# A change to a kernel

A Trainium2 kernel in raw Bass. Each change is traced through the code before it is run; then its result is given, and at the end why.

## The inputs

From the reference program:

~~~python
D_MODEL = 1024
BATCH = 1
SEQ = 256
DEPTH = 2
N_META = 16
N_HEADS = 16
N_KV_HEADS = 4
HEAD_DIM = 64
GROUP = N_HEADS // N_KV_HEADS
WINDOW = 128
BLOCK = 128
ATTN_SCALE = 1.0 / math.sqrt(HEAD_DIM)
Q_DIM = N_HEADS * HEAD_DIM
KV_DIM = N_KV_HEADS * HEAD_DIM
QKV_DIM = Q_DIM + 2 * KV_DIM
NEG_INF = -1e30
NUM_BUCKETS = 32
MAX_EXACT = NUM_BUCKETS // 2
MAX_DISTANCE = 128
RWKV_HEAD = 64
RWKV_HEADS = D_MODEL // RWKV_HEAD
D_DECAY_LORA = 64
D_AAA_LORA = 64
D_GATE_LORA = 160
GN_EPS = 64e-5
D_FF = int(round(8 * D_MODEL / 3 / 256)) * 256
N_EXPERTS = 8
TOP_K = 2
D_FF_EXPERT = 7 * D_MODEL // 2
ALPHA = (2 * DEPTH) ** 0.25
BETA = (8 * DEPTH) ** -0.25
LN_EPS = 1e-5
N_ATTN = (DEPTH + 1) // 2
N_RWKV = DEPTH // 2
kernel_name = "hybrid_swa_sink_rwkv7_moe_deepnorm"
~~~

The reference program's inputs, by name, type and shape:

~~~text
x: float32 [1, 256, 1024]
meta_tokens: float32 [16, 1024]
rel_bias: float32 [32, 16]
ln_mix_g: float32 [2, 1024]
ln_mix_b: float32 [2, 1024]
ln_ffn_g: float32 [2, 1024]
ln_ffn_b: float32 [2, 1024]
attn_w_qkv: float32 [1, 1024, 1536]
attn_b_qkv: float32 [1, 1536]
attn_sinks: float32 [1, 16]
attn_w_o: float32 [1, 1024, 1024]
rwkv_mu: float32 [1, 6, 1024]
rwkv_w0: float32 [1, 1024]
rwkv_w1: float32 [1, 1024, 64]
rwkv_w2: float32 [1, 64, 1024]
rwkv_a0: float32 [1, 1024]
rwkv_a1: float32 [1, 1024, 64]
rwkv_a2: float32 [1, 64, 1024]
rwkv_g1: float32 [1, 1024, 160]
rwkv_g2: float32 [1, 160, 1024]
rwkv_k_k: float32 [1, 1024]
rwkv_k_a: float32 [1, 1024]
rwkv_r_k: float32 [1, 16, 64]
rwkv_w_rkv: float32 [1, 3, 1024, 1024]
rwkv_lnx_g: float32 [1, 1024]
rwkv_lnx_b: float32 [1, 1024]
rwkv_w_o: float32 [1, 1024, 1024]
ffn_w_gu: float32 [1, 1024, 5632]
ffn_w_down: float32 [1, 2816, 1024]
moe_router: float32 [1, 1024, 8]
moe_w_gu: float32 [1, 8, 1024, 7168]
moe_w_down: float32 [1, 8, 3584, 1024]
~~~

## The kernel

This version passes the check below. Parts that the changes do not touch are left out, as marked.

~~~python
from contextlib import ExitStack
import numpy as np
import concourse.bass as bass
from concourse import mybir
from concourse.alu_op_type import AluOpType as ALU
F32, I32 = mybir.dt.float32, mybir.dt.int32
F32R = mybir.dt.float32r
ACT = mybir.ActivationFunctionType
AX = mybir.AxisListType
P = 128
D = 1024
# ... lines 12 to 17 stand in the diff
FT, FTE = D_FF // P, D_FFE // P
ALPHA = 4 ** 0.25
LN_EPS, GN_EPS = 1e-5, 64e-5
DECAY = float(np.exp(-0.5))
NEG = -1e30
TILES = 16
SLOTS = 7
SL_K, SL_V, SL_Q, SL_WO = 0, 1, 2, 6
SL_GU = SL_WO + 4
SL_DN = SL_GU + FT
SL_RKV = SL_DN + FT * KC // TILES
SL_O2 = SL_RKV + 12
SL_MOE = SL_O2 + 4
N_SLABS = SL_MOE
Q_TILES = [(0, 96, 96), (96, 96, 192), (192, 80, 224)]
KEYS = [[(0, 0, N_META), (1, N_META, 96)], [(0, 0, N_META), (1, N_META, 192)], [(0, 0, N_META), (1, 64, T)]]
KN_AT = [0, 97, 290]
KN_ALL = 515
KN_MAX = 225
V_TILES = [[(0, 96)], [(0, 128), (1, 64)], [(2, 128), (3, 96)]]
V_ROWS = [(2, 0, 0, 0, 16), (2, 16, 0, 64, 64), (2, 80, 1, 0, 48), (3, 0, 1, 48, 80), (3, 80, 4, 0, 16)]
UNITS = [(r // 2, 2 * s + r % 2) for s in range(4) for r in range(6)]
KEPT_K, KEPT_V = 4, 7
Q_MAX = 96
LINE = 2 * T - 1
CH = 64
N_CH = 1 + SEQ // CH
START = [0] + [N_META + CH * i for i in range(SEQ // CH)]
TEXT = slice(N_META, T)
LEVELS = [2, 4, 8, 16, 32]
VECS = ["g0", "b0", "g1", "b1", "g2", "b2", "g3", "b3", "mu_r", "mu_k", "mu_v", "mu_w", "mu_a", "mu_g",
        "w0", "a0", "k_k", "k_a", "r_k", "lnx_g", "lnx_b", "b_q"]
VCOL = {n: KC * i for i, n in enumerate(VECS)}
VCOL["b_k"] = KC * len(VECS)
N_VEC = KC * len(VECS) + 2
ON_SCALAR = ("um", "bk", "xm", "sam", "y")
ON_GPSIMD = ("otm", "ttm0", "ttm")
def recurrence_order():
    def halves(names, c, i=0):
        return [(x, c, i, g) for x in names for g in range(2)]
    parts = {}
    for c in range(N_CH):
        more = ["bk"] if c < N_CH - 1 else []
        parts["first", c] = (halves(["b_ra", "k_ra", "l_v"] + more, c),
                             halves(["b_ra", "k_ra", "ttm0", "ttm", "tm0", "tm", "vnat"] + more, c))
        for i in range(len(levels_of(c))):
            both = ("tu", "tut") if i < len(levels_of(c)) - 1 else ("tut",)
            parts["level", c, i] = (halves(["u"], c, i) + [(x, c, i, g) for g in range(2) for x in both],
                                    halves(["otm", "um", "t+"], c, i))
        parts["x", c] = halves(["x"], c), halves(["xm"], c)
        parts["sa", c] = halves(["sa"], c), halves(["sam"], c)
        parts["y", c] = halves(["y"], c), halves(["y"], c)
        for i in range(2):
            parts[f"bonus{i}", c] = [("bonus", c, i, 0)], [("bonus", c, i, 0)]
        parts["s", c] = halves(["s"], c), halves(["st0", "st"], c)
    order = [("first", 0)] + [("level", 0, i) for i in range(len(levels_of(0)))]
    for c in range(N_CH):
        state = [("x", c), ("sa", c)] + ([("y", c)] if c else []) + ([("s", c)] if c < N_CH - 1 else [])
        if c == N_CH - 1:
            state[1:1], state[3:3] = [("bonus0", c)], [("bonus1", c)]
        ahead = []
        if c + 1 < N_CH:
            ahead = [("first", c + 1)] + [("level", c + 1, i) for i in range(len(levels_of(c + 1)))]
        while state or ahead:
            if ahead:
                order.append(ahead.pop(0))
            if state:
                order.append(state.pop(0))
    pe = [x for part in order for x in parts[part][0]]
    steps = [x for part in order for x in parts[part][1]]
    counts = [{x: n + 1 for n, x in enumerate(y)} for y in
              (pe, [x for x in steps if x[0] not in ON_SCALAR + ON_GPSIMD],
               [x for x in steps if x[0] in ON_SCALAR], [x for x in steps if x[0] in ON_GPSIMD])]
    return order, *counts
def tokens_of(c):
    return CH if c else N_META
# ... lines 94 to 100 stand in the diff
R_BANK = [0, 1, 2, 3, 2, 3, 0, 1]
GROUP = 512
QUADS = 4
PIECE = 448
GROUPS = D_FFE // (QUADS * PIECE)
KT = PIECE // 32
OUT_PIECE = D // QUADS
BIG = 2 * QUADS * PIECE
PH = KC // 2
BIG_GU = 2 * GROUPS * PH
BIG_EXPERT = BIG_GU + D_FFE * D // P // BIG
N_BIG = EXPERTS * BIG_EXPERT
BIG_SLOTS = 8
IN_RING = [2, 3, 0, 1]
IN_ARENA, IN_ROWS = 3, 1
CAP = 96
TOKENS = T - N_META
TT = TOKENS // P
PASSES = -(-TOKENS // CAP)
HALF = EXPERTS // 2 * CAP
JOBS = 2 * KC
X_BANK = [4, 5, 0, 1, 2, 3, 6, 7]
RT_LOGITS, RT_SEL, RT_EXP, RT_POS, RT_FLAG, RT_GATES = 1, 8, 10, 11, 13, 19
GN_NORMED, GN_SUM, GN_ROOT = 9, 17, 18
def gn_scaled(k):
    return GN_ROOT + (1 if k == 0 else 2 * k)
def gn_out(k):
    return GN_ROOT + (2 * k + 3 if k < KC - 1 else 2 * KC)
LN_READY = 10
LAST_SCALED = 15
FRONT = 6
ARENA = 28800
SPARE = 2496
NORM_BANK = [4, 4, 0, 4]
BIG_SLOTS_AT, BIG_PUT, BIG_SCATTER = 0, 1, 1
BLK = 32
BLOCKS = CAP // BLK
MASKS = ["low2", "low2T", "upper_eq", "upper"] + [f"off{b}" for b in LEVELS] + ["eye64"]
def build(nc, A, OUT):
    ctx = ExitStack()
    with ctx:
        def sb(name, shape, dtype=F32):
            return ctx.enter_context(nc.sbuf_tensor(name, shape, dtype))
# ... lines 144 to 150 left out
        rstd = sb("rstd", [P, T])
# ... lines 152 to 156 left out
        wc = sb("wc", [P, KC, N_CH])
        flag = ctx.enter_context(nc.sbuf_tensor("flag", [P, 1], I32))
        with nc.sbuf_tensor("arena", [P, ARENA], F32) as arena, nc.sbuf_tensor("spare", [P, SPARE], F32) as spare:
# ... lines 160 to 165 left out
        PS = ctx.enter_context(nc.psum_tensor("PS", [P, 8, 512], F32))
        scratch = nc.dram_tensor("bias_lines", (HEADS, 2 * LINE), F32, kind="Internal").ap()
# ... lines 168 to 176 left out
        to_head = carve(len(MASKS) * CH, KC, 32, memory=spare)
        from_head = carve(len(MASKS) * CH + KC * 32, KC, P, memory=spare)
# ... lines 179 to 182 left out
        def by_group(x):
            return x.rearrange("p (j c) -> p j c", j=4)
# ... lines 185 to 193 left out
        bias = carve(4196, HEADS * KN_ALL)
# ... lines 195 to 200 left out
        rbias = carve(20132, HEADS)
        bv = carve(20148, 256)
        sinks = carve(20404, HEADS)
# ... lines 204 to 207 left out
        def bias_of(t):
            n = Q_TILES[t][2] + 1
            s = HEADS * KN_AT[t]
            return bias[:, s:s + HEADS * n].rearrange("p (h k) -> p h k", h=HEADS)
# ... lines 212 to 222 left out
        kk = carve(6528, KC, T)
# ... lines 224 to 243 left out
        um, otm, xm, sam, st, *vnat = slot
# ... lines 245 to 277 left out
        before = next_of(EXPERTS, EXPERTS)
# ... lines 279 to 300 left out
        stats, mean_var = rstd[:, 0:24].rearrange("p (t c) -> p t c", t=TT), rstd[:, 24:28].rearrange("p (t c) -> p t c", t=TT)
        off_mean, warm = rstd[:, 28:30], rstd[:, 30:31]
# ... lines 303 to 350 left out
        r_kept = sem("r_times_decay_kept")
        rk_steps, rk_set = sem("receptance_times_key"), sem("bonus_terms_set")
        pads = sem("pads_cleared")
        pre_dve, pre_act, pre_pe = sem("prep_vector_steps"), sem("prep_scalar_steps"), sem("prep_sums")
# ... lines 355 to 372 left out
        def moved(j, b, last=False):
            bank, at = out_at(b, last)
            return (y_rows[BLK * b:BLK * (b + 1), OUT_PIECE * j:OUT_PIECE * (j + 1)],
                    PS[BLK * j:BLK * (j + 1), bank, at:at + OUT_PIECE])
# ... lines 377 to 441 left out
        def _(pool):
            pool.dma_start(bv[0:1, :], A["b_v"]).then_inc(s_bv, 16)
            pool.dma_start(sinks[:, :], A["sinks"].broadcast_to([P, HEADS])).then_inc(s_sinks, 16)
# ... lines 445 to 449 left out
            pool.dma_start(scratch, line[0:HEADS, :])\
                .then_inc(s_line_out, 16)
            pool.wait_ge(s_line_out, 16)
            for t, (q0, qn, kn) in enumerate(Q_TILES):
                at = 1
                for s, k0, k1 in KEYS[t]:
                    src = bass.AP(tensor=scratch.tensor, offset=s * LINE + T - q0 - qn + k0,
                                  ap=[[1, qn], [2 * LINE, HEADS], [1, k1 - k0]])
# ... lines 458 to 467 left out
            pool.dma_start(to_head[:, :, :], A["to_head"]).then_inc(s_const, 16)
            pool.dma_start(from_head[:, :, :], A["from_head"]).then_inc(s_const, 16)
# ... lines 470 to 499 left out
            pool.wait_ge(r_kept, 8)
            pool.wait_ge(pre_dve, PRE["st"])
            order, PT, DV, AV, PV = recurrence_order()
            levels_done = []
            for part, c, *level in order:
# ... lines 505 to 519 left out
                elif part == "level":
# ... lines 521 to 527 left out
                elif part == "x" and c:
# ... lines 529 to 543 left out
        def _(pe):
# ... lines 545 to 576 left out
            def keep_clock(n, bank):
                for _ in range(n):
                    mm = pe.matmul(PS[:, bank, 0:P], same_head[:, :], ones_d[:, :], start=True, stop=True)
                return mm
            def layer_norm(l):
# ... lines 582 to 592 left out
                for k in range(KC):
                    pe.wait_ge(ln_act[l], k + 1)
                    for j in range(4):
                        mm = pe.matmul(PS[32 * j:32 * j + 32, 1, 0:n], ones_d[:, 0:32], by_group(sq[:, k, cols])[:, j, :],
# ... lines 597 to 601 left out
                for j in range(4):
                    mm = pe.matmul(PS[:, NORM_BANK[l] + j, 0:n], ones_d[32 * j:32 * j + 1, :], rstd[32 * j:32 * j + 1, 0:n],
# ... lines 604 to 608 left out
            for i in range(3):
                n = min(512, 2 * LINE - 512 * i)
                pe.matmul(PS[0:HEADS, i, 0:n], rbias[0:33, :], onehot[0:33, 512 * i:512 * i + n],
# ... lines 612 to 659 left out
            def transposes(u):
                t, m = UNITS[u]
                qn, parts = Q_TILES[t][1], V_TILES[t]
# ... lines 663 to 665 left out
                for p in range(2):
                    for i, (_, n) in enumerate(parts):
                        at = qn * (len(parts) * p + i)
# ... lines 669 to 671 left out
            def probs_times_values(w):
                t, m = UNITS[2 * w]
                qn, parts = Q_TILES[t][1], V_TILES[t]
# ... lines 675 to 679 left out
                for i, (tile, n) in enumerate(parts):
                    for p in range(2):
                        g = 2 * (m // 4) + p
                        out = PS[64 * p:64 * p + 64, 4 + w % 2, 0:2 * qn].rearrange("p (m q) -> p m q", m=2)
                        mm = pe.matmul(out, vn[0:n, tile, 64 * g:64 * g + 64], prT[0:n, w % 2, p, i, :, 0:qn],
                                       start=i == 0, stop=i == len(parts) - 1)
# ... lines 686 to 704 left out
            for u in range(len(UNITS)):
# ... lines 706 to 714 left out
                if s == 3:
# ... lines 716 to 720 left out
                    elif r == 4:
# ... lines 722 to 742 left out
                    products(2 * j + (SL_GU + f), (SL_GU + f) % 2, P,
                             [(KC * i + k, h_hi[:, k, :], h_lo[:, k, :], PS[:, 2 * f + i, 0:T], k == 0, k == KC - 1)
                              for k in range(KC) for i in range(2)], before=before)
            pe.wait_ge(gu_free, FT + 1)
            linear(SL_DN, 8, FT, lambda k: dh_hi[:, k, :], lambda k: dh_lo[:, k, :], (dense_split, lambda k: k + 1))
            layer_norm(1)
            pe.wait_ge(s_lora1, 16)
            for k in range(KC):
                pe.wait_ge(mixed, k + 1)
                pe.matmul(PS[:, 0, 0:T], lora1[:, k, 128:256], mix_g[:, k, :], start=k == 0, stop=k == KC - 1)
                for q in range(4):
                    mm = pe.matmul(PS[32 * q:32 * q + 32, 1, 0:T], lora1[:, k, 256:288], mix_g[:, k, :],
                                   start=k == 0, stop=k == KC - 1)
            mm.then_inc(l1_ps, 1)
            for k in range(KC):
                pe.wait_ge(mixed, 8 + 2 * (k + 1))
                for p, x in ((0, mix_w), (1, mix_a)):
                    mm = pe.matmul(PS[64 * p:64 * p + 64, 2, 0:T], lora1[:, k, 64 * p:64 * p + 64], x[:, k, :],
                                   start=k == 0, stop=k == KC - 1)
            mm.then_inc(l1_ps, 1)
            def bank_free(i):
                if i >= 8:
                    x = ITEMS[i - 8][0] == "g"
                    pe.wait_ge(g_kept if x else l2_kept,
                               len([0 for y in ITEMS[:i - 7] if (y[0] == "g") == x]))
            pe.wait_ge(s_lora2, 32)
            pe.wait_ge(l1_kept, 2)
            for i, (name, m) in enumerate(ITEMS):
                at = slice(P * m, P * (m + 1))
                if name == "g" and m % 4 == 0:
                    for j in range(4):
                        bank_free(i + j)
                        pe.matmul(PS[:, (i + j) % 8, 0:T], g2[:, 0, P * (m + j):P * (m + j + 1)], hidden[:, 1, :],
                                  start=True, stop=False)
                    for j in range(4):
                        pe.matmul(PS[:, (i + j) % 8, 0:T], g2[32 * j:32 * j + 32, 1, P * (m + j):P * (m + j + 1)],
                                  hidden[32 * j:32 * j + 32, 2, :], start=False, stop=True).then_inc(l2_ps, 1)
                elif name == "w":
                    bank_free(i)
                    bank_free(i + 1)
                    for p in range(2):
                        pe.matmul(PS[:, (i + p) % 8, 0:T], w2a2[64 * p:64 * p + 64, at],
                                  hidden[64 * p:64 * p + 64, 0, :], start=True, stop=True).then_inc(l2_ps, 1)
            def head_rows_of_k():
# ... lines 787 to 803 stand in the diff
                    base = SL_RKV + 4 * i
                    def before(t):
                        m, k = divmod((n - base) * TILES + t, KC)
                        if k == 0:
                            if i == 0:
                                bank_free(len(ITEMS) + m)
                            elif i == 1:
# ... lines 811 to 820 stand in the diff
                    products(n, n % 2, P, [(t, mix_hi[i][:, k, cols], mix_lo[i][:, k, cols],
                                            PS[:, R_BANK[m] if i == 2 else m, cols], k == 0, k == KC - 1)
                                           for t in range(TILES) for m, k in [divmod((n - base) * TILES + t, KC)]],
                             before=before)
                    if i == 2 and n == base:
                        head_rows_of_k()
                    if i == 2 and n == base + 1:
                        norms_of_k()
            def group_norm():
                pe.wait_ge(c_dve, len(DV))
                for m in range(KC):
                    pe.wait_ge(c_act, AV["y", N_CH - 1, 0, m // 4])
                    pe.matmul(PS[:, m, TEXT], mean_head[:, :], r_[:, m, TEXT], start=True, stop=True).then_inc(gn_pe, 1)
                for m in range(KC):
                    pe.wait_ge(gn_act, m + 1)
                    for j in range(4):
                        mm = pe.matmul(PS[32 * j:32 * j + 32, 0, 0:CH], to_head[:, m, :],
                                       by_group(sq[:, m, TEXT])[:, j, :], start=m == 0, stop=m == KC - 1)
                mm.then_inc(gn_pe, 1)
                pe.wait_ge(gn_dve, GN_ROOT)
                for m in range(KC):
                    for j in range(4):
                        mm = pe.matmul(PS[:, 4 + j, CH * m:CH * (m + 1)], from_head[32 * j:32 * j + HEADS, m, :],
                                       rstd[32 * j:32 * j + HEADS, 0:CH], start=True, stop=True)
                    mm.then_inc(gn_pe, 1)
            def per_head(g, b, n_out, width, *pairs, col=0):
                for m in range(4 * g, 4 * g + 4):
                    at = col + CH * (m - 4 * g)
                    for i, (lhsT, rhs) in enumerate(pairs):
                        for p in range(2):
                            mm = pe.matmul(PS[64 * p:64 * p + n_out, b + g, at:at + width],
                                           lhsT(m, p), rhs(m, p), start=i == 0, stop=i == len(pairs) - 1)
                mm.then_inc(c_pe, 1)
            def by_feature(x, c):
                return lambda m, p: x[64 * p:64 * p + 64, m, START[c]:START[c] + tokens_of(c)]
            def rows_of(x, c):
                return lambda m, p: x[64 * p:64 * p + 64, m, START[c]:START[c] + CH]
            def by_token(x, c, width):
                return lambda m, p: x[64 * p:64 * p + tokens_of(c), m, 0:width]
            def with_r_kk(x, c, g, b):
                n = tokens_of(c)
                for m in range(4 * g, 4 * g + 4):
                    out = PS[:, b + g, 2 * CH * (m % 4):2 * CH * (m % 4 + 1)].rearrange("p (k t) -> p k t", k=2)
                    for p in range(2):
# ... lines 865 to 875 left out
            state = lambda m, p: st[64 * p:64 * p + 64, m, :]
# ... lines 877 to 881 left out
            pe.wait_ge(r_kept, 8)
            pe.wait_ge(pre_dve, PRE["st"])
            levels = 0
            for part, c, *level in order:
                n, q = tokens_of(c), c % 2
                last = len(levels_of(c)) - 1
                if part == "first":
                    A, B, K, V = (rows_of(x, c) for x in (kk, a_, k_, v_))
# ... lines 890 to 904 left out
                elif part == "level":
# ... lines 906 to 922 left out
                elif part == "x":
                    pairs = [(by_token(mak[q], c, n), by_token(vnat[q], c, CH))]
                    if c:
                        pairs.append((by_feature(kk, c), state))
                    for g in range(2):
                        dv(g, "vnat", c)
                        if c:
                            dv(g, "st", c - 1)
                            dv(g, "y", c - 1)
                        per_head(g, 4, n, CH, *pairs)
                elif part == "sa":
# ... lines 934 to 937 left out
                elif part == "y":
# ... lines 939 to 947 left out
                elif part[:-1] == "bonus":
# ... lines 949 to 1038 left out
            def scatter(q, e, part):
                pe.wait_ge(yn_split, 2 * q + (part + 1))
                bank = 4 + 2 * part
                at = slice(GROUP * part, GROUP * (part + 1))
                for t in range(TT):
                    to = put[0:CAP, e, P * t:P * (t + 1)]
                    pe.matmul(PS[:, bank + t, :], to, yn_hi[0:CAP, at], start=True, stop=False)
                    mm = pe.matmul(PS[:, bank + t, :], to, yn_lo[0:CAP, at], start=False, stop=True)
                mm.then_inc(scattered, 1)
            def expert(o, q, e):
# ... lines 1049 to 1056 left out
                def gate_or_up(i, w):
                    phase, bank = i // PH, 3 * (i // PH % 2)
# ... lines 1059 to 1067 left out
                    for c in range(2):
                        k = 2 * (i % PH) + c
                        mm = pieces(lambda j, b: PS[quad(j), bank + b, 0:PIECE],
# ... lines 1071 to 1074 left out
                def down(i, w, blocks=range(BLOCKS)):
# ... lines 1076 to 1081 left out
                    for t, parts in tiles.items():
                        g, c = divmod(t, KT)
                        if c == 0 and parts[0][0] == 0:
                            pe.wait_ge(hidT_set, GROUPS * q + (g + 1))
                        mm = pieces(lambda j, b: PS[quad(j), out_at(b, by_block)[0],
                                                    out_at(b, by_block)[1]:out_at(b, by_block)[1] + OUT_PIECE],
                                    lambda b: hid_T[:, g, b, BLK * c:BLK * (c + 1)], parts,
# ... lines 1089 to 1093 left out
                for i in range(BIG_GU if by_block else BIG_EXPERT):
# ... lines 1095 to 1102 left out
                    elif i == BIG_SCATTER:
                        scatter(q - 1, e - 1, 0)
                        scatter(q - 1, e - 1, 1)
                if by_block:
                    for b in range(BLOCKS):
                        for i in range(BIG_GU, BIG_EXPERT):
# ... lines 1109 to 1114 left out
                            elif b == BLOCKS - 1:
# ... lines 1116 to 1133 left out
        def _(act):
# ... lines 1135 to 1147 left out
            def layer_norm(l):
# ... lines 1149 to 1154 left out
                act.activation(rstd[:, 0:n], rstd[:, 0:n], ACT.Sqrt).then_inc(ln_act[l], 1)
# ... lines 1156 to 1207 left out
            def keep_transposed(u):
                t, m = UNITS[u]
                qn, parts = Q_TILES[t][1], V_TILES[t]
                act.wait_ge(pT_ps, u + 1)
                src = PS[:, 2 + u % 2, 0:2 * len(parts) * qn].rearrange("p (b i q) -> p b i q", b=2, i=len(parts))
                for i, (_, n) in enumerate(parts):
# ... lines 1214 to 1252 left out
                for k in ks:
                    act.wait_ge(mixed, 24 + 8 * i + k + 1)
                    act.activation(mix_hi[i][:, k, :], mix[i][:, k, :], ACT.Copy).then_inc(mix_hi_set, 1)
            act.wait_ge(l1_ps, 1)
            act.activation(hidden[:, 1, :], PS[:, 0, 0:T], ACT.Sigmoid)
            act.activation(hidden[:, 2, :], PS[:, 1, 0:T], ACT.Sigmoid).then_inc(l1_kept, 1)
            act.wait_ge(l1_ps, 2)
            act.activation(hidden[0:64, 0, :], PS[0:64, 2, 0:T], ACT.Tanh)
            act.activation(hidden[64:128, 0, :], PS[64:128, 2, 0:T], ACT.Copy).then_inc(l1_kept, 1)
            for i, (name, m) in enumerate(ITEMS):
                if name == "g":
                    continue
                act.wait_ge(l2_ps, i + 1)
                out, bias = (cum, "w0") if name == "w" else (a_, "a0")
                act.activation(out[:, m, :], PS[:, i % 8, 0:T], ACT.Sigmoid, bias=v_of(bias, m)).then_inc(l2_kept, 1)
                if name == "a":
                    round_mix(0, [m])
            for j in range(12):
                n = SL_RKV + j
                if n + 2 < SL_O2:
                    round_slab(n + 2)
                if j < 8:
                    act.wait_ge(slab_used, n + 1)
                    for m in (2 * j % 8, 2 * j % 8 + 1):
                        act.activation((v_, k_)[j // 4][:, m, :], PS[:, m, 0:T], ACT.Copy).then_inc(rkv_kept, 1)
                if j in (0, 1):
                    round_mix(1, range(4 * j, 4 * j + 4))
                if j == 4:
                    act.wait_ge(pre_dve, PRE["scan1"])
                    act.activation(e1[:, :, :], cum[:, :, :], ACT.Exp, scale=-DECAY).then_inc(pre_act, 1)
                if j in (5, 6):
                    round_mix(2, range(4 * (j - 5), 4 * (j - 5) + 4))
                if j == 5:
                    act.wait_ge(pre_act, PRE_A["e1"])
                    act.activation(em[:, :, :], cum[:, :, :], ACT.Exp, scale=DECAY).then_inc(pre_act, 1)
                if j in (6, 7):
                    act.wait_ge(mixed, 48)
                    act.wait_ge(rkv_kept, 8 + 4 * (j - 5))
                    for k in range(4 * (j - 6), 4 * (j - 5)):
                        a = act.activation(z[:, k, :], k_[:, k, :], ACT.Square, scale=v_of("k_k", k))
                    a.then_inc(pre_act, 1)
                if j == 7:
                    for k in range(KC):
                        a = act.activation(kk[:, k, :], k_[:, k, :], ACT.Copy, scale=v_of("k_k", k))
# ... lines 1297 to 1303 stand in the diff
                n, q = tokens_of(c), c % 2
                i = level[0] if level else 0
                at = {"x": 4, "sa": 6, "y": 4, "level": 0, "first": 2}.get(part)
                name = {"x": "x", "sa": "sa", "y": "y", "level": "u", "first": "bk"}.get(part)
                if at is None or part == "first" and c == N_CH - 1:
                    continue
                start = START[c]
                if part == "y":
                    act.wait_ge(rk_set, c)
                for g in range(2):
                    heads = slice(4 * g, 4 * g + 4)
                    act.wait_ge(c_pe, PT[name, c, i, g])
                    rows = PS[:, at + g, 0:256].rearrange("p (m t) -> p m t", m=4)
                    if part == "first":
                        out, rows = bk_nat[q][:, :, heads, :], PS[:, 2 + g, :].rearrange("p (k m t) -> p k m t", k=2, m=4)
                    elif part == "level":
                        out, rows = um[:, heads, 0:n], rows[:, :, 0:n]
                    elif part == "y":
                        out, rows = r_[:, heads, start:start + n], rows[:, :, 0:n]
                    else:
                        out = (xm if part == "x" else sam)[:, heads, :]
                    act.activation(out, rows, ACT.Copy).then_inc(c_act, 1)
                    kept = kept + 1
                if part == "level" and c == N_CH - 1 and i >= 2:
                    act.wait_ge(c_pe, PT["s", N_CH - 2, 0, 1])
                    for j in ((), (), (0, 1), (2,), (3,))[i]:
                        round_quarter(SL_O2, j)
            assert kept == len(AV)
            for m in range(KC):
                act.wait_ge(gn_dve, GN_NORMED + m)
                act.activation(sq[:, m, TEXT], r_[:, m, TEXT], ACT.Square).then_inc(gn_act, 1)
            act.wait_ge(gn_dve, GN_SUM)
            act.activation(rstd[:, 0:CH], rstd[:, 0:CH], ACT.Sqrt).then_inc(gn_act, 1)
            round_slab(SL_O2 + 1)
            for k in range(KC):
                act.wait_ge(gn_dve, gn_out(k))
                act.activation(out_hi[:, k, TEXT], r_[:, k, TEXT], ACT.Copy).then_inc(out_hi_set, 1)
            for n in range(SL_O2 + 2, SL_MOE):
                round_slab(n)
            layer_norm(2)
            def round_rows(o):
                for t in range(TT):
                    act.wait_ge(hn_ps, TT * o + (t + 1))
# ... lines 1347 to 1374 left out
            def round_last_out(o, q):
                act.activation(warm, warm, ACT.Sqrt)
# ... lines 1377 to 1396 left out
            def last_norm():
                act.wait_ge(last_dve, LAST_SCALED - 4)
                act.activation(mean_var[:, :, 1], mean_var[:, :, 1], ACT.Sqrt).then_inc(last_act, 1)
# ... lines 1400 to 1425 left out
        def _(dve):
            class Steps:
# ... lines 1428 to 1433 left out
                def mark(self, ins):
                    self.n = self.n + 1
                    ins.then_inc(self.s, 1)
            tt = lambda o, a, b, op=ALU.mult: dve.tensor_tensor(out=o, in0=a, in1=b, op=op)
            def split_slab(n):
# ... lines 1439 to 1441 left out
                tt(w_lo[:, n % 2, :], ring[:, n % SLOTS, :], w_hi[:, n % 2, :].bitcast(F32), ALU.subtract)\
                    .then_inc(slab_taken, 1)
            def left(lo, x, hi, wait, value, done):
                dve.wait_ge(wait, value)
                tt(lo, x, hi.bitcast(F32), ALU.subtract).then_inc(done, 1)
# ... lines 1447 to 1457 left out
            def layer_norm(l):
# ... lines 1459 to 1462 left out
                for k in range(KC):
                    s.mark(dve.tensor_tensor(out=z[:, k, cols], in0=z[:, k, cols], in1=PS[:, 0, cols], op=ALU.subtract))
                dve.wait_ge(ln_pe[l], 2)
                n, bank = (cols.stop - cols.start) // 4, NORM_BANK[l]
                s.mark(dve.tensor_scalar(rstd[:, 0:n], PS[:, 1, 0:n], LN_EPS, 1.0 / D ** 2, ALU.add, ALU.mult))
                dve.wait_ge(ln_act[l], 9)
                s.step(dve.reciprocal(rstd[:, 0:n], rstd[:, 0:n]))
                dve.wait_ge(ln_pe[l], 3)
                for k in range(KC):
                    s.mark(dve.scalar_tensor_tensor(out=by_group(z[:, k, cols]), in0=by_group(z[:, k, cols]),
                                                    scalar=v_of(f"g{l}", k), in1=PS[:, bank:bank + 4, 0:n],
# ... lines 1474 to 1484 left out
            for i in range(3):
                n = min(512, 2 * LINE - 512 * i)
                dve.wait_ge(s_line_ps, i + 1)
                dve.tensor_copy(line[0:HEADS, 512 * i:512 * i + n], PS[0:HEADS, i, 0:n]).then_inc(s_line, 1)
# ... lines 1489 to 1493 left out
            def biased(u):
# ... lines 1495 to 1504 left out
                sc.mark(dve.tensor_reduce(out=mn[0:qn, u % 4, :], in_=pr[0:qn, u % 4, :, 0:kn + 1], axis=AX.X, op=ALU.min))
# ... lines 1506 to 1516 left out
            for u, (t, m) in enumerate(UNITS):
# ... lines 1518 to 1522 left out
                nr.step(dve.reciprocal(rden[0:qn, :], den[0:qn, u % 4, :]))
# ... lines 1524 to 1539 left out
            for f in range(FT):
# ... lines 1541 to 1544 left out
                tt(gu[:, :], sg[:, :], PS[:, 2 * (f % 2), 0:T]).then_inc(dense_gate, 1)
                dve.wait_ge(dense_gate, f + 1)
                tt(dh[:, f % 2, :], gu[:, :], PS[:, 2 * (f % 2) + 1, 0:T]).then_inc(gu_free, 1)
# ... lines 1548 to 1554 left out
            def shift(k):
                dve.wait_ge(ln_act[1], LN_READY + k)
                tt(z[:, k, 1:T], h[:, k, 0:T - 1], h[:, k, 1:T], ALU.subtract)
                s.mark(dve.tensor_scalar(z[:, k, 0:1], h[:, k, 0:1], -1.0, None, ALU.mult))
# ... lines 1559 to 1563 left out
                left(mix_lo[i][:, k, :], mix[i][:, k, :], mix_hi[i][:, k, :], mix_hi_set, 8 * i + k + 1, mix_split)
            def keep_gate(m):
                i = ITEMS.index(("g", m))
                dve.wait_ge(l2_ps, i + 1)
                dve.tensor_copy(g_[:, m, :], PS[:, i % 8, 0:T]).then_inc(g_kept, 1)
            shift(0)
            for k in range(KC):
                if k + 1 < KC:
                    shift(k + 1)
                dve.wait_ge(xx_steps, k + 1)
                mixture(mix_g, "mu_g", k)
            for k in range(KC):
                mixture(mix_w, "mu_w", k)
                mixture(mix_a, "mu_a", k)
            for k in range(KC):
                mixture(mix[0], "mu_v", k)
            split_slab(SL_RKV + 1)
            for m in range(4):
                keep_gate(m)
            for k in range(2):
                split_mix(0, k)
            for m in range(4, 8):
                keep_gate(m)
            for k in range(2, KC):
                split_mix(0, k)
            s = Steps(pre_dve)
            flat = lambda x: x.rearrange("p a b -> p (a b)")
            def pre(name, ins):
                s.step(ins)
                assert s.n == PRE[name], name
            def keep_r(m):
                dve.wait_ge(pre_act, PRE_A["e1"])
                dve.memset(r_[:, m, 0:N_META], 0.0)
                tt(r_[:, m, TEXT], PS[:, R_BANK[m], TEXT], e1[:, m, TEXT]).then_inc(r_kept, 1)
            pre("omk", dve.tensor_scalar(omk, vec[:, VCOL["k_a"]:VCOL["k_a"] + KC], -1.0, 1.0, ALU.mult, ALU.add))
            pre("restart", dve.memset(restart[:, :, :], 1.0))
            for c in range(N_CH):
                i = dve.memset(restart[:, :, START[c]:START[c] + 1], 0.0)
            pre("starts", i)
            for j in range(12):
                n = SL_RKV + j
                if j == 8:
                    dve.wait_ge(slab_used, n + 1)
# ... lines 1607 to 1613 stand in the diff
                if j in (0, 1):
                    for k in range(4 * j, 4 * j + 4):
                        mixture(mix[1], "mu_k", k)
                if j in (1, 2):
                    for k in range(4 * (j - 1), 4 * j):
                        split_mix(1, k)
                if j in (2, 3):
                    dve.wait_ge(l2_kept, 16)
                    for k in range(4 * (j - 2), 4 * (j - 1), 2):
                        i = dve.tensor_tensor_scan(flat(cum[:, k:k + 2, :]), flat(restart), flat(cum[:, k:k + 2, :]),
                                                   0.0, ALU.mult, ALU.add)
                    pre(f"scan{j - 2}", i)
                if j in (4, 5):
                    for k in range(4 * (j - 4), 4 * (j - 4) + 4):
                        mixture(mix[2], "mu_r", k)
                if j in (5, 6):
                    for k in range(4 * (j - 5), 4 * (j - 4)):
                        split_mix(2, k)
                if j == 6:
                    dve.wait_ge(pre_act, PRE_A["em"])
                    pre("a_em", tt(a_[:, :, :], a_[:, :, :], em[:, :, :]))
                if j == 7:
                    for k in range(KC):
                        i = dve.tensor_scalar(em[:, k, :], em[:, k, :], omk[:, k:k + 1], None, ALU.mult)
                    pre("em_omk", i)
                    for k in range(KC):
                        i = dve.scalar_tensor_tensor(out=em[:, k, :], in0=a_[:, k, :], scalar=v_of("k_a", k),
                                                     in1=em[:, k, :], op0=ALU.mult, op1=ALU.add)
# ... lines 1642 to 1658 stand in the diff
                        t = START[c] + tokens_of(c)
                        i = tt(kk[:, :, START[c] + 1:t], kk[:, :, START[c] + 1:t], e1[:, :, START[c]:t - 1])
                    pre("kk_e1", i)
                    pre("wc", dve.tensor_copy(wc[:, :, 0:N_CH - 1], e1[:, :, N_META - 1:START[N_CH - 1]:CH]))
                if j > 9:
                    dve.wait_ge(slab_used, n + 1)
                    keep_r(2 * j - 16)
                    keep_r(2 * j - 15)
            dve.wait_ge(r_kept, 8)
            pre("st", dve.memset(st[:, :, :], 0.0))
            order, PT, DV, AV, PV = recurrence_order()
            steps = []
            gn = Steps(gn_dve)
            def gated_bonus(i):
                dve.wait_ge(c_dve, DV["bonus", N_CH - 1, i, 0])
                for m in range(4 * i, 4 * i + 4):
                    gn.mark(dve.scalar_tensor_tensor(out=z[:, m, TEXT], in0=z[:, m, TEXT], scalar=v_of("lnx_b", m),
                                                     in1=g_[:, m, TEXT], op0=ALU.add, op1=ALU.mult))
            def step(ins):
                ins.then_inc(c_dve, 1)
                steps.append(ins)
            def begin():
                if len(steps) > 1:
                    dve.wait_ge(c_dve, len(steps) - 1)
            def mask(name, n):
                i = MASKS.index(name)
                return masks[:, i:i + 1, 0:n].broadcast_to([P, KC // 2, n])
            for part, c, *level in order:
                n, q = tokens_of(c), c % 2
                i = level[0] if level else 0
                def both(product, out, a, b=None, op=ALU.mult, width=n):
                    for g in range(2):
                        one(g, product, out, a, b, op, width)
                def one(g, product, out, a, b=None, op=ALU.mult, width=n):
                    def half(x):
                        if isinstance(x, int):
                            return PS[:, x + g, 0:256].rearrange("p (m t) -> p m t", m=4)[:, :, 0:width]
                        return x if x.shape[1] == KC // 2 else x[:, 4 * g:4 * g + 4, 0:width]
                    if product:
                        dve.wait_ge(c_pe, PT[product, c, i, g])
                    begin()
                    step(dve.tensor_copy(half(out), half(a)) if b is None else tt(half(out), half(a), half(b), op))
                if part == "first":
                    at = MASKS.index("upper_eq")
                    wide = [P, 2, KC // 2, n]
                    for x, out, b in (("b_ra", b_ra[q], 0), ("k_ra", k_ra[q], 2)):
                        for g in range(2):
                            dve.wait_ge(c_pe, PT[x, c, 0, g])
                            begin()
                            step(tt(out[:, :, 4 * g:4 * g + 4, 0:n],
# ... lines 1709 to 1716 left out
                elif part == "level":
                    kinds = slice(0, 2) if i < len(levels_of(c)) - 1 else slice(1, 2)
                    for g in range(2):
# ... lines 1720 to 1722 left out
                        step(tt(t, t, PS[:, 2 + g, :].rearrange("p (k m t) -> p k m t", k=2, m=4)[:, kinds, :, 0:n],
# ... lines 1724 to 1727 left out
                elif part[:-1] == "bonus":
# ... lines 1729 to 1731 left out
                    step(tt(z[:, 4 * i:4 * i + 4, TEXT], PS[:, 0:4, TEXT], v_[:, 4 * i:4 * i + 4, TEXT]))
                    gated_bonus(i)
                elif part == "s":
                    both("s", st, st, 6, ALU.add, width=CH)
                    both(None, st, st, wc[:, :, c:c + 1].broadcast_to([P, KC, CH]), width=CH)
            assert len(steps) == len(DV)
            for m in range(KC):
                dve.wait_ge(gn_pe, m + 1)
                gn.mark(tt(r_[:, m, TEXT], r_[:, m, TEXT], PS[:, m, TEXT], ALU.subtract))
            dve.wait_ge(gn_pe, KC + 1)
            gn.mark(dve.tensor_scalar(rstd[:, 0:CH], PS[:, 0, 0:CH], 1.0 / HD, GN_EPS, ALU.mult, ALU.add))
            assert gn.n == GN_SUM
            dve.wait_ge(gn_act, KC + 1)
            gn.mark(dve.reciprocal(rstd[:, 0:CH], rstd[:, 0:CH]))
            def scale(k):
                dve.wait_ge(gn_pool, k + 1)
                dve.wait_ge(gn_pe, 2 * KC + 1)
                gn.mark(dve.scalar_tensor_tensor(out=by_group(r_[:, k, TEXT]), in0=by_group(gated_y[:, k, TEXT]),
# ... lines 1750 to 1756 left out
            for k in range(KC):
# ... lines 1758 to 1760 left out
                gn.mark(tt(r_[:, k, TEXT], r_[:, k, TEXT], z[:, k, TEXT], ALU.add))
# ... lines 1762 to 1771 left out
            s.mark(dve.tensor_copy(logits_T, PS[0:EXPERTS, 6, TEXT]))
# ... lines 1773 to 1777 left out
            s.step(tt(cmp_b[:, :, :, :], other, own, ALU.is_equal))
            s.step(tt(cmp_b[:, :, :, :], cmp_b[:, :, :, :], before[:, :, :].unsqueeze(1).broadcast_to(four)))
            s.step(tt(cmp_a[:, :, :, :], other, own, ALU.is_gt))
            s.step(tt(cmp_a[:, :, :, :], cmp_a[:, :, :, :], cmp_b[:, :, :, :], ALU.add))
# ... lines 1782 to 1786 left out
            s.step(tt(ex[:, :, :], lg[:, :, :], top[:, :].unsqueeze(2).broadcast_to(two), ALU.subtract))
            assert s.n == RT_EXP
            def split_rows(o, t):
                dve.wait_ge(hn_hi_set, TT * o + (t + 1))
                two_banks = lambda x: x.rearrange("p (b c) -> p b c", b=2)
                tt(two_banks(hn_lo[:, t, :]), PS[:, 2 * t:2 * t + 2, :], two_banks(hn_hi[:, t, :]).bitcast(F32),
                   ALU.subtract).then_inc(hn_split, 1)
            def build_picks(first, half):
                four = [P, TT, EXPERTS // 2, CAP]
                at = slice(4 * half, 4 * half + 4)
                tt(pick[:, :, at, :], first.unsqueeze(1).unsqueeze(1).broadcast_to(four),
# ... lines 1798 to 1817 left out
            s.step(tt(gates[:, :, :], ex[:, :, :], sel[:, :, :]))
            s.step(dve.tensor_reduce(out=top[:, :], in_=gates[:, :, :], axis=AX.X, op=ALU.add))
            s.step(dve.reciprocal(top[:, :], top[:, :]))
            s.step(tt(gates[:, :, :], gates[:, :, :], top[:, :].unsqueeze(2).broadcast_to(two)))
            s.step(dve.tensor_copy(gates_hl[:, :, 0, :], gates[:, :, :]))
            s.step(tt(gates_hl[:, :, 1, :], gates[:, :, :], gates_hl[:, :, 0, :].bitcast(F32), ALU.subtract))
            assert s.n == RT_GATES
            def keep_slot_gates(o):
# ... lines 1826 to 1829 left out
                tt(slot_gate[0:CAP, :], slot_gate[0:CAP, :], PS[0:CAP, 4, EXPERTS:at * EXPERTS:at], ALU.add)\
# ... lines 1831 to 1854 left out
            def add_out(q, part):
                dve.wait_ge(scattered, 2 * q + (part + 1))
                for t in range(TT):
                    at = z_rows[:, t, GROUP * part:GROUP * (part + 1)]
                    tt(at, at, PS[:, 4 + 2 * part + t, :], ALU.add).then_inc(zsum[3], 1)
            def expert(o, q, e):
# ... lines 1861 to 1866 left out
                for g in range(GROUPS):
                    dve.wait_ge(gated, GROUPS * q + (g + 1))
                    tt(hid, hid, PS[:, 0:BLOCKS, 0:PIECE]).then_inc(gate_used, 1)
                    dve.wait_ge(gate_used, GROUPS * q + (g + 1))
                    dve.wait_ge(big_used, BIG_EXPERT * q + 2 * PH * (g + 1))
                    tt(hid, hid, PS[:, 3:3 + BLOCKS, 0:PIECE]).then_inc(rows_set, 1)
# ... lines 1873 to 1894 left out
            for half in range(2):
                dve.wait_ge(scattered, 2 * (EXPERTS - 1) + (half + 1))
                for t in range(TT):
                    at = z_rows[:, t, GROUP * half:GROUP * (half + 1)]
                    s.mark(tt(at, at, PS[:, 4 + 2 * half + t, :], ALU.add))
                for t in range(TT):
# ... lines 1901 to 1904 left out
                    else:
                        s.mark(ins)
            for t in range(TT):
# ... lines 1908 to 1910 left out
                else:
                    s.mark(ins)
# ... lines 1913 to 1915 left out
            s.mark(dve.scalar_tensor_tensor(out=first_rows, in0=first_rows, scalar=mean_var[:, 0, 0:1], in1=gb[:, 0, first_at],
                                            op0=ALU.subtract, op1=ALU.mult))
            dve.wait_ge(last_act, 1)
            s.step(dve.reciprocal(mean_var[:, :, 1], mean_var[:, :, 1]))
# ... lines 1920 to 1924 left out
            for c in range(1, 4):
                t, at = last_part(c)
                dve.wait_ge(last_act, c + 1)
                s.step(tt(z_rows[:, t, at], z_rows[:, t, at], gb[:, 0, at]))
                tt(z_rows[:, t, at], z_rows[:, t, at], gb[:, 1, at], ALU.add).then_inc(last_out_set, 1)
# ... lines 1930 to 1946 left out
def constants():
# ... lines 1948 to 1964 left out
    before = np.broadcast_to((np.arange(8)[None, :] < np.arange(8)[:, None]).astype(np.float32), (P, 8, 8))
# ... lines 1966 to 1969 left out
    to_head = np.zeros((P, KC, 32), np.float32)
    from_head = np.zeros((P, KC, P), np.float32)
    for m in range(KC):
        to_head[i, m, 2 * m + i // 64] = 1.0
        for j in range(4):
            from_head[32 * j + 2 * m + i // 64, m, i] = 1.0
    return {"to_head": to_head, "from_head": from_head, "places": places, "onehot": onehot.reshape(33, 2 * LINE), "squares": squares, "masks": masks,
# ... lines 1977 to 1979 left out
def layout(x, meta_tokens, rel_bias, ln_mix_g, ln_mix_b, ln_ffn_g, ln_ffn_b, attn_w_qkv, attn_b_qkv, attn_sinks,
# ... lines 1981 to 1988 left out
    parts = [slabs_of(tiles_of(wk)), v_slab, slabs_of(tiles_of(wq)), slabs_of(tiles_of(attn_w_o[0][feats])),
             slabs_of(gate_up_tiles(ffn_w_gu[0])), slabs_of(tiles_of(ffn_w_down[0]))]
    parts += [slabs_of(tiles_of(rwkv_w_rkv[0, i])) for i in (2, 1, 0)] + [slabs_of(tiles_of(rwkv_w_o[0]))]
# ... lines 1992 to 2005 left out
    return {
        "h0": h0.T.reshape(KC, P, T).transpose(1, 0, 2),
        "slabs": np.concatenate(parts, 0),
        "moe": np.concatenate(moe, 0),
        "vecs": np.concatenate([chunked(v) for v in vecs], 1),
        "rel_bias": np.concatenate([rel_bias[:, order], np.full((1, HEADS), NEG, np.float32)], 0),
# ... lines 2012 to 2029 left out
~~~

## The check

Each version is built for the chip and then run in the instruction-level simulator with its race detector on. The run must end, and the outputs must be finite and agree with the reference within bounds. A version can fail by a data race, a semaphore race, a deadlock, NaN or inf, wrong values, a read of memory that it has not written, or a refusal by the build. The simulator fills memory that was never written with NaN and refuses most reads of bytes that still belong to an earlier tile.

## Change 1, to the kernel above

~~~diff
--- before.py
+++ after.py
@@ -12,6 +12,7 @@
 KC = D // P
 N_META, SEQ = 16, 256
 T = N_META + SEQ
+QT = T // 4
 HEADS, KV_HEADS, HD = 16, 4, 64
 WINDOW = 128
 D_FF, D_FFE, EXPERTS = 2816, 3584, 8
@@ -94,7 +95,7 @@
 def levels_of(c):
     return [b for b in LEVELS if b < tokens_of(c)]
 PRE = {n: i + 1 for i, n in enumerate(["omk", "restart", "starts", "scan0", "scan1", "a_em", "em_omk", "k_em",
-                                       "sums", "root", "k", "kk0", "kk1", "kk2", "a", "kk_e1", "wc", "st"])}
+                                       "sums", "root", "k", "kk0", "kk1", "a", "kk_e1", "wc", "st"])}
 PRE_A = {n: i + 1 for i, n in enumerate(["e1", "em", "square0", "square", "kk", "sqrt"])}
 ITEMS = [(x, m) for names, ms in (("wa", (0, 1)), ("g", (0, 1, 2, 3)), ("wa", (2, 3)), ("g", (4, 5, 6, 7)),
                               ("wa", (4, 5, 6, 7))) for m in ms for x in names]
@@ -787,17 +788,20 @@
                 pe.wait_ge(pre_act, PRE_A["square"])
                 pe.wait_ge(rkv_kept, 16)
                 for m in range(KC):
-                    mm = pe.matmul(PS[0:HEADS, 7, 0:T], to_head[:, m, 0:HEADS], z[:, m, :], start=m == 0, stop=m == KC - 1)
+                    for j in range(4):
+                        mm = pe.matmul(PS[32 * j:32 * j + 32, 7, 0:QT], to_head[:, m, :], by_group(z[:, m, :])[:, j, :],
+                                       start=m == 0, stop=m == KC - 1)
                 mm.then_inc(pre_pe, 1)
             def norms_of_k():
                 pe.wait_ge(pre_dve, PRE["root"])
                 pe.wait_ge(r_kept, 2)
-                for m in range(6):
-                    pe.matmul(PS[:, (4 + m) % 8, 0:T], from_head[0:HEADS, m, :], rstd[0:HEADS, :], start=True, stop=True)
-                for m in range(6, KC):
-                    for i in range(2):
-                        mm = pe.matmul(PS[:, 4 + 2 * (m - 6) + i, T:T + T // 2], from_head[0:HEADS, m, :],
-                                       rstd[0:HEADS, T // 2 * i:T // 2 * (i + 1)], start=True, stop=True)
+                for m in range(KC):
+                    bank, at = (4, QT * m) if m < KC - 1 else (0, T)
+                    if m == KC - 1:
+                        pe.wait_ge(r_kept, 4)
+                    for j in range(4):
+                        mm = pe.matmul(PS[:, bank + j, at:at + QT], from_head[32 * j:32 * j + HEADS, m, :],
+                                       rstd[32 * j:32 * j + HEADS, 0:QT], start=True, stop=True)
                 mm.then_inc(pre_pe, 1)
             for i in range(3):
                 for n in range(SL_RKV + 4 * i, SL_RKV + 4 * (i + 1)):
@@ -811,10 +815,9 @@
                                 pe.wait_ge(rkv_kept, m + 1)
                             elif m < 4:
                                 pe.wait_ge(rkv_kept, 8 + m + 1)
-                            elif m < 6:
-                                pe.wait_ge(r_kept, m - 1)
                             else:
-                                pe.wait_ge(pre_dve, PRE["kk1"])
+                                pe.wait_ge(r_kept, m - 1 if m < 6 else m - 5)
+                                pe.wait_ge(pre_dve, PRE["kk0"])
                         if m == 0:
                             pe.wait_ge(mix_split, 8 * i + k + 1)
                     cols = TEXT if i == 2 else slice(0, T)
@@ -1297,7 +1300,7 @@
                     a.then_inc(pre_act, 1)
                 if j == 8:
                     act.wait_ge(pre_dve, PRE["sums"])
-                    act.activation(rstd[0:HEADS, :], rstd[0:HEADS, :], ACT.Sqrt).then_inc(pre_act, 1)
+                    act.activation(rstd[:, 0:QT], rstd[:, 0:QT], ACT.Sqrt).then_inc(pre_act, 1)
             order, PT, DV, AV, PV = recurrence_order()
             kept = 0
             for part, c, *level in order:
@@ -1607,7 +1610,7 @@
                     keep_r(0)
                     keep_r(1)
                     dve.wait_ge(pre_pe, 1)
-                    s.mark(dve.tensor_scalar(rstd[0:HEADS, :], PS[0:HEADS, 7, 0:T], 1e-24, None, ALU.max))
+                    s.mark(dve.tensor_scalar(rstd[:, 0:QT], PS[:, 7, 0:QT], 1e-24, None, ALU.max))
                     assert s.n == PRE["sums"]
                 if n + 2 < SL_O2:
                     split_slab(n + 2)
@@ -1642,17 +1645,16 @@
                     pre("k_em", i)
                 if j == 8:
                     dve.wait_ge(pre_act, PRE_A["sqrt"])
-                    pre("root", dve.reciprocal(rstd[0:HEADS, :], rstd[0:HEADS, :]))
+                    pre("root", dve.reciprocal(rstd[:, 0:QT], rstd[:, 0:QT]))
                     pre("k", tt(k_[:, :, :], k_[:, :, :], em[:, :, :]))
                 if j == 9:
                     dve.wait_ge(slab_used, n + 1)
                     keep_r(2)
                     keep_r(3)
                     dve.wait_ge(pre_pe, 2)
-                    s.mark(tt(kk[:, 0:4, :], kk[:, 0:4, :], PS[:, 4:8, 0:T]))
-                    s.mark(tt(kk[:, 4:6, :], kk[:, 4:6, :], PS[:, 0:2, 0:T]))
-                    parts = kk[:, 6:8, :].rearrange("p m (i t) -> p (m i) t", i=2)
-                    pre("kk2", tt(parts, parts, PS[:, 4:8, T:T + T // 2]))
+                    s.mark(tt(by_group(kk[:, KC - 1, :]), by_group(kk[:, KC - 1, :]), PS[:, 0:4, T:T + QT]))
+                    parts = kk[:, 0:KC - 1, :].rearrange("p m (j t) -> p m j t", j=4)
+                    pre("kk1", tt(parts, parts, PS[:, 4:8, 0:QT * (KC - 1)].rearrange("p j (m t) -> p m j t", t=QT)))
                     pre("a", dve.scalar_tensor_tensor(out=a_[:, :, :], in0=a_[:, :, :], scalar=-1.0, in1=kk[:, :, :],
                                                       op0=ALU.mult, op1=ALU.mult))
                     for c in range(N_CH):
~~~

### Trace

1. The diff, in order.
   - Header: `QT = T // 4`, with T = 16 + 256 = 272, so QT = 68.
   - `PRE`: the name "kk2" goes; "a" and all later names drop by one.
   - `head_rows_of_k`: one product per m into `PS[0:HEADS, 7, 0:T]` becomes four, into `PS[32j:32j+32, 7, 0:68]`.
   - `norms_of_k`: m = 0..6 write banks 4+j at columns 68m; m = 7 writes banks 0+j at 272..340, after `r_kept` 4.
   - `before(t)`: r products with m >= 4 wait on `r_kept` and on "kk0".
   - ACT Sqrt, DVE max and DVE reciprocal now act on `rstd[:, 0:QT]`.
   - DVE j == 9: three multiplications into `kk` become two, from banks 0..3 and from banks 4..7.

2. Semaphore numbers. In `PRE`, "sums" = 9, "root" = 10, "k" = 11, "kk0" = 12, "kk1" = 13, "a" = 14. The DVE stream marks sums (the printed assert expects 9), then steps root and k, marks once (12), then `pre("kk1", ...)` asserts 13. These match. Nothing printed after the change names "kk2".

3. `head_rows_of_k`. Stationary `to_head[:, m, :]` is [128, 32], moving `by_group(z[:, m, :])[:, j, :]` is [128, 68], and the output is 32 partitions by 68. Do four open accumulation groups in bank 7 clear each other? The Trainium skill's PSUM page says that a first matmul clears the bank on the quadrants it writes. Quadrant j has only group j, so `start=m == 0` touches its own bits. The contraction takes all 128 rows in each, so no two distinct row tiles share the bank. Bank 7 earlier held k for m = 7, and `pe.wait_ge(rkv_kept, 16)` covers its reader.

4. Are all 128 rows of `PS[:, 7, 0:QT]` written before DVE reads them? Four j times 32 output rows is 128. `to_head` is (P, KC, 32), zero outside columns 2m and 2m+1, and the DMA loads it whole. Rows 16..31 of each quadrant are therefore 0; `ALU.max` with 1e-24 raises them, Sqrt gives 1e-12 and reciprocal 1e12. They stay finite, and `rstd[32 * j:32 * j + HEADS, 0:QT]` skips them.

5. `rstd` ordering: DVE waits `pre_pe` 1, writes sums; ACT waits "sums" and applies Sqrt; DVE waits `PRE_A["sqrt"]` and steps "root"; PE waits "root". Its earlier norm readers in `layer_norm(1)` were covered by `dve.wait_ge(ln_pe[l], 3)`. The next printed writer, group norm, comes after DVE's `dve.wait_ge(pre_pe, 2)`. The wider partition range keeps the same chain.

6. `norms_of_k` placement. m = 0, j = 0: bank 4, columns 0..68. m = 3, j = 2: bank 6, 204..272. m = 6, j = 3: bank 7, 408..476, within 512. m = 7: bank j, 272..340. `from_head` is set at `32 * j + 2 * m + i // 64` for every j, so each row group finds its head. Does any bank receive two row groups at once? Bank 4+j takes only row group j, and bank j likewise; the neighbouring r products use all rows. Each result is a single matmul, so clearing bits elsewhere in the bank leaves finished data intact.

7. Banks 0..3 still hold r for m = 0..3 in columns 16..272 at that time. Would m = 7 collide with `keep_r`? Before it, `pe.wait_ge(r_kept, 4)` stands, and that counts `keep_r(0)` to `keep_r(3)`. Does this new wait close a cycle? DVE at j == 9 waits `slab_used` for slab SL_RKV+9, runs `keep_r(2)` and `keep_r(3)`, and only then waits `pre_pe` 2. That slab's products precede `norms_of_k` on PE. No printed wait makes `keep_r(3)` depend on the norms. The increment inside `products` is in left-out lines, but the same signal gates the earlier reads of v, k and r out of their banks.

8. Following r products. m = 4 writes bank 2 after `r_kept` 3 and kk0; m = 5 writes bank 3 after 4 and kk0. m = 6 goes to bank 0 (count 1) and m = 7 to bank 1 (count 2). kk0 is the read of `PS[:, 0:4, T:T + QT]`, the only remaining reader of those banks from before. kk1 reads banks 4..7, while PE writes 0..3. The recurrence, which reuses 4..7, waits `r_kept` 8 and "st", both after kk1. The removed wait on kk1 is accounted for.

9. The kk0 multiplication: `by_group(kk[:, KC - 1, :])` is [128, 4, 68] and `PS[:, 0:4, T:T + QT]` is [128, 4, 68], j then t on both sides. It fits, with one PSUM input.

10. The kk1 multiplication: `kk[:, 0:KC - 1, :].rearrange("p m (j t) -> p m j t", j=4)` has shape [128, 7, 4, 68]. The other input, `PS[:, 4:8, 0:QT * (KC - 1)].rearrange("p j (m t) -> p j m t", t=QT)`, has shape [128, 4, 7, 68]. Do they agree? The counts are equal, 1904 per partition, but dimension 1 is 7 against 4 and dimension 2 is 4 against 7. The order of m and j was not exchanged on either side to match.

11. What would the stream do if only the count mattered? Element 0..67 pairs m = 0, j = 0 on both sides. Element 68 of `kk` is m = 0, j = 1, while PSUM gives bank 4, column 68, which is m = 1, j = 0. Nearly all later runs of 68 take another head's and another time's norm, so `kk` would be wrong and with it "a", the state and the output. It cannot come out right.

12. Is the mismatch met earlier, in the build? The kernel's other calls reshape operands even where the stream order is already the same: `two_banks(hn_lo[:, t, :])` turns 1024 contiguous elements into [2, 512] only to match two banks, and `by_group(kk[:, KC - 1, :])` turns 272 into [4, 68]. The removed code did it with `"p m (i t) -> p (m i) t"`. Broadcasts are likewise expanded to exact shapes. That is consistent with elementwise operands having to agree in shape, not merely in count. The Trainium skill does not say whether such a check exists.

13. Weighing. Semaphores, banks, quadrants and written bytes close. The operand mismatch in kk1 is certain on every schedule. A shape check would stop it when the instruction is created, before any simulation; lacking one, the result would be wrong values. The forecast is a refusal of `tt(parts, parts, ...)` at build, with wrong values as the second possibility.

Verdict before the run: the build refuses it (chance of passing: 3 in 100).

### Result

The version passed the check. It also gave the right result on a Trainium2 chip.

## Why change 1 passed

A near version failed with a data race:

~~~text
PsumBankConflict: PSUM bank conflict (core 0): DVE READ(PS) and the earlier PE WRITE(PS) both use PSUM bank 2, partitions 0-31, and nothing orders them: the earlier instruction is PE instruction #3006 and engine DVE is only synchronized with PE instructions through #2975.
Prior Instruction I-3092 :  PE Matmult out=[dt.float32@PS_set+1296:[[4096, 128], [1, 68]]] in=[dt.float32@rstd_set+17408:[[272, 16], [1, 68]], dt.float32@spare_set+161536:[[2496, 16], [1, 128]]] start_tensor_calc=True stop_tensor_calc=True tile_size=(32, 128) tile_position=(64, 0) 
[cut]
~~~

From that version to this one:

~~~diff
--- before.py
+++ after.py
@@ -798,4 +798,6 @@
                 for m in range(KC):
                     bank, at = (4, QT * m) if m < KC - 1 else (0, T)
+                    if m == KC - 1:
+                        pe.wait_ge(r_kept, 4)
                     for j in range(4):
                         mm = pe.matmul(PS[:, bank + j, at:at + QT], from_head[32 * j:32 * j + HEADS, m, :],
~~~

The weak spot is the last feature block. Eight pieces of 68 columns need 544, more than the 512 of a bank, so m = 7 goes to banks 0 to 3 at columns 272 to 340, while those banks still hold r for m = 0 to 3 in columns 16 to 272. The columns are disjoint. That does not help: by the Trainium skill's PSUM page, and by the message, a conflict counts by bank and quadrant.

The line that keeps it right is `pe.wait_ge(r_kept, 4)`, under `if m == KC - 1:`. The near version lacks only those two lines and is left with `pe.wait_ge(r_kept, 2)`, which covers `keep_r(0)` and `keep_r(1)` alone. The message's PE write fits the unguarded matmul: 1296 = 2 * 512 + 272, 68 columns, tile position (64, 0), hence m = 7, j = 2, bank 2. The DVE read is not identified further; it is likely `keep_r(2)`, whose `R_BANK` entry is 2.

The wait closes no cycle. At j == 9 DVE waits for that slab's products, which precede `norms_of_k` on PE, and runs `keep_r(2)` and `keep_r(3)` before `dve.wait_ge(pre_pe, 2)`.

The trace in hindsight. Step 10 went wrong. It set the PSUM operand down as `"p j (m t) -> p j m t"` and found [128, 4, 7, 68] against [128, 7, 4, 68]. The hunk has `"p j (m t) -> p m j t"`: the output puts m before j, so both operands are [128, 7, 4, 68]. The misreading was taken as fact without a second look at the right-hand side of the pattern. Element 68 then pairs m = 0, j = 1 with bank 5, column 0, which is where `norms_of_k` puts that piece (bank 4 + j, column 68m).

Steps 11 and 12 fall with it: there is no mispairing and no shape to refuse. The "certain" fault of step 13 rested on this alone. Step 7 had already found the real risk and the line that closes it, with a sound argument against deadlock; steps 2 to 6, 8 and 9 recount correctly.

To carry over. When a change parks a new result in unused columns of a PSUM bank, check that the writer waits for every pending reader of that bank, by count. Before calling an operand pair mismatched, reread both rearrange patterns and pair one element past the first run.
